# A change to a kernel

A Trainium2 kernel in raw Bass. Each change is traced through the code before it is run; then its result is given, and at the end why.

## The inputs

From the reference program:

~~~python
D_MODEL = 1024
BATCH = 1
SEQ = 256
DEPTH = 2
GRID_W = 64
CTX_LEN = 256
N_HEADS = 8
N_KV_HEADS = 2
HEAD_DIM = 64
GROUP = N_HEADS // N_KV_HEADS
WINDOW = 128
BLOCK = 128
ROPE_BASE = 10000.0
ROPE_FREQS = HEAD_DIM // 4
CONF_W = 256
CONF_K = 31
SC_W = 256
SC_K = 3
FN_W = 256
FN_GROUPS = 4
FN_GROUP_W = FN_W // FN_GROUPS
N_BRANCH = 4
Q_W = N_HEADS * HEAD_DIM
KV_W = N_KV_HEADS * HEAD_DIM
IN_SIZES = (Q_W, KV_W, KV_W, 2 * CONF_W, SC_W, SC_W, SC_W, FN_W, N_BRANCH * D_MODEL)
IN_W = Q_W + 2 * KV_W + 2 * CONF_W + 3 * SC_W + FN_W + N_BRANCH * D_MODEL
D_FF = 2816
FFN_K = 3
EPS = 1e-6
NEG_INF = -1e30
kernel_name = "hybrid_parallel_mixer_dit_block"
_drawn_inputs = setup_inputs
def setup_inputs(seed: int = 0) -> dict:
    key = jax.random.key(seed)
    ks = jax.random.split(key, 25)
    D = D_MODEL
    def nrm(k, shape, s):
        return jax.random.normal(k, shape, jnp.float32) * s
    return {
        "x": nrm(ks[0], (BATCH, SEQ, D), 1.0),
        "c": nrm(ks[1], (BATCH, D), 1.0),
        "ctx": nrm(ks[2], (BATCH, CTX_LEN, D), 1.0),
        "c_ctx": nrm(ks[3], (D,), 1.0),
        "w_ada": nrm(ks[4], (DEPTH, D, 6 * D), 0.5 * D ** -0.5),
        "b_ada": nrm(ks[5], (DEPTH, 6 * D), 0.02),
        "g_mix": 1.0 + nrm(ks[6], (DEPTH, D), 0.02),
        "w_in": nrm(ks[7], (DEPTH, D, IN_W), D ** -0.5),
        "attn_sink": nrm(ks[8], (DEPTH, N_HEADS), 1.0),
        "conf_dw_w": nrm(ks[9], (DEPTH, CONF_K, CONF_W), CONF_K ** -0.5),
        "conf_dw_b": nrm(ks[10], (DEPTH, CONF_W), 0.02),
        "conf_ln_g": 1.0 + nrm(ks[11], (DEPTH, CONF_W), 0.02),
        "conf_ln_b": nrm(ks[12], (DEPTH, CONF_W), 0.02),
        "sc_w": nrm(ks[13], (DEPTH, SC_K, SC_W), SC_K ** -0.5),
        "w_br_attn": nrm(ks[14], (DEPTH, Q_W, D), Q_W ** -0.5),
        "w_br_conf": nrm(ks[15], (DEPTH, CONF_W, D), CONF_W ** -0.5),
        "w_br_sconv": nrm(ks[16], (DEPTH, SC_W, D), SC_W ** -0.5),
        "w_br_fourier": nrm(ks[17], (DEPTH, FN_W, D), FN_W ** -0.5),
        "w_out": nrm(ks[18], (DEPTH, D, D), D ** -0.5),
        "g_ffn": 1.0 + nrm(ks[19], (DEPTH, D), 0.02),
        "w_up": nrm(ks[20], (DEPTH, D, 2 * D_FF), D ** -0.5),
        "ffn_dw_w": nrm(ks[21], (DEPTH, FFN_K, D_FF), FFN_K ** -0.5),
        "ffn_dw_b": nrm(ks[22], (DEPTH, D_FF), 0.02),
        "w_down": nrm(ks[23], (DEPTH, D_FF, D), D_FF ** -0.5),
        "g_final": 1.0 + nrm(ks[24], (D,), 0.02),
    }
def setup_inputs(seed=0):
    import zlib
    import numpy as np
    out = dict(_drawn_inputs(seed))
    spreads = {}
    factors = {'ctx': 3.307,
     'g_mix': 4.827,
     'attn_sink': 8.0,
     'conf_dw_b': 64.0,
     'conf_ln_g': 200.0,
     'conf_ln_b': 200.0,
     'g_ffn': 20.199,
     'ffn_dw_b': 29.533,
     'g_final': 23.077}
    for name, (base, spread) in spreads.items():
        noise = np.random.default_rng([zlib.crc32(name.encode()), seed]).standard_normal(out[name].shape)
        drawn = base * np.exp(spread * noise) if base else spread * noise
        out[name] = __import__('jax').numpy.asarray(drawn.astype(out[name].dtype))
    for name, factor in factors.items():
        out[name] = (out[name] * factor).astype(out[name].dtype)
    return out
~~~

## The kernel

This version passes the check below. Parts that the changes do not touch are left out, as marked.

~~~python
from contextlib import ExitStack
import concourse.bass as bass
from concourse import mybir
F32 = mybir.dt.float32
F32R = mybir.dt.float32r
BF16 = mybir.dt.bfloat16
ALU = mybir.AluOpType
ACT = mybir.ActivationFunctionType
AX = mybir.AxisListType
P = 128
D = 1024
DEPTH = 2
SEQ = 256
CTX = 256
KD = D // P
N_HEADS = 8
HEAD = 64
Q_W, KV_W = 512, 128
CONF_W, CONF_K = 256, 31
SC_W, SC_K = 256, 3
FN_W = 256
D_FF = 2816
HALF_FF = D_FF // 2 // P
EPS = 1e-6
NT = SEQ + CTX
PAD = (CONF_K - 1) // 2
SLOTS = 4
AHEAD = 3
TAPS = 2 * CONF_K
POOL_STEPS = 2 * CONF_K
ADA_A, ADA_B = 16, 32
ADA_L = ADA_A + ADA_B
PHASES = [("in", 18, 8), ("fn", 8, 10), ("sc", 8, 10), ("at", 12, 8), ("cf", 8, 10), ("out", 8, 8),
          ("up0", 22, 8), ("dn0", 8, HALF_FF), ("up1", 22, 8), ("dn1", 8, HALF_FF)]
START, SIZE, LEN = {}, [], {}
for _name, _count, _tiles in PHASES:
    START[_name] = len(SIZE)
    LEN[_name] = _count
# ... lines 39 to 53 stand in the diff
SPLIT_IN_NORM = {0: 0, 2: 1, 4: 2}
FILLS = []
for _n in range(TOTAL):
    FILLS.append(("w", _n))
    if _n - AHEAD in ADA_AT:
        FILLS.append(("ada", ADA_AT[_n - AHEAD]))
PLACE = {_f: _p for _p, _f in enumerate(FILLS)}
def ada_vectors(a):
    return 2 if a < ADA_L or a % ADA_L < 16 else 1
ADA_STEPS, _s = {}, 0
for _kind, _a in FILLS:
    if _kind == "ada":
        _s += ada_vectors(_a)
        ADA_STEPS[_a] = _s
AT_ORDER = [(0, 0), (0, 1), (1, 0), (1, 1), (0, 2), (2, 0), (2, 1), (1, 2), (3, 0), (3, 1), (2, 2), (3, 2)]
VEC, _at = {}, 0
for _name, _n in [("cc", 2 * KD), ("b_ada", DEPTH * ADA_L), ("g_mix", DEPTH * KD), ("g_ffn", DEPTH * KD),
                  ("g_final", KD), ("sink", DEPTH * N_HEADS), ("conf_w", DEPTH * TAPS), ("conf_b", DEPTH * 2),
                  ("ln_g", DEPTH * 2), ("ln_b", DEPTH * 2), ("sc_w", DEPTH * 2 * SC_K),
                  ("ffn_w", DEPTH * 2 * HALF_FF * 3), ("ffn_b", DEPTH * 2 * HALF_FF), ("eps", 1), ("one", 1)]:
    VEC[_name] = _at
    _at += _n
NVEC = _at
MAT, _at = {}, 0
for _name, _n in [("ident", 128), ("mean", 128), ("fold", 32), ("rot", 128), ("chan", 256), ("pos", 1024),
                  ("cos", 256), ("sin", 256)]:
    MAT[_name] = _at
    _at += _n
NMAT = _at
def normed(r, s):
    return (2 * r if r < 4 else 7) + s + 1
class Step:
    def __init__(self, n, idx, i=None):
        self.n, self.idx, self.i = n, idx, i
        self.slot = n % SLOTS
    def up(self, base, per=4):
        return base if self.i is None else base + per * self.i
# ... lines 91 to 94 left out
def walk(eng, layer, name, step, lead=0, skip=0, keep=0):
    first, count = layer * PER_LAYER + START[name], LEN[name]
# ... lines 97 to 101 left out
    for idx in range(lead, min(skip * SLOTS, count)):
# ... lines 103 to 108 left out
    for idx in range(max(lead, groups * SLOTS), count):
        step(Step(first + idx, idx))
def program(nc, io):
    ctx = ExitStack()
    with ctx:
        base = -(-nc.sbuf_base // 32) * 32
        top = [base]
        def at(name, shape, dt, offset):
            return nc.alloc_sbuf_tensor_at(name, [P] + shape, dt, offset=offset)
        def place(name, shape, dt=F32):
# ... lines 119 to 123 left out
            return at(name, shape, dt, offset)
# ... lines 125 to 143 left out
        v = place("v", [NT // P, KV_W])
        glu = place("glu", [2, 2, SEQ + 2 * PAD])
        acc = place("acc", [2, NT])
        t_off = top[0]
        prob2 = place("prob", [2, NT])
        probT = place("probT", [2, NT])
        sqb = place("sqb", [NT])
        sqa = place("sqa", [NT])
        mat = place("mat", [NMAT])
        vec = place("vec", [NVEC])
        csil = place("csil", [KD, 2])
        csil_wide = at("csil_wide", [KD, 32], F32, t_off + 4 * NT * 2)
        mod = place("mod", [2, ADA_L, 2])
        gsc = place("gsc", [2, 2, KD])
        nsink = place("nsink", [DEPTH * N_HEADS])
        small = place("small", [2, 6, 2])
        band = at("band", [3, P], BF16, top[0])
        top[0] += 2 * 3 * P
        root_col = place("root_col", [NT // P])
        ada_part = place("ada_part", [2, P * KD // 32])
        assert top[0] <= nc.sbuf_usable_end, (top[0], nc.sbuf_usable_end)
        mg_hi = at("mg_hi", [KD, NT], F32R, y_off)
        mg_lo = at("mg_lo", [KD, NT], F32R, y_off + 4 * KD * NT)
        assert y_off + 4 * NT * 2 * HALF_FF <= t_off
        hid_hi = at("hid_hi", [HALF_FF, NT], F32R, y_off)
        hid_lo = at("hid_lo", [HALF_FF, NT], F32R, y_off + 4 * HALF_FF * NT)
        x_in = at("x_in", [KD, NT], F32, q_off)
        ada_first = at("ada_first", [FIRST_SLOTS, KD, 2 * P], F32, y_off)
        assert y_off + 4 * FIRST_SLOTS * KD * 2 * P <= q_off + 4 * 5 * NT
        pc = at("pc", [2, NT], F32, y_off + 4 * 16 * NT)
        cx = at("cx", [2, 2, SEQ + 2], F32, y_off + 4 * 18 * NT)
        tmp = [at(f"tmp{b}", [NT], F32, t_off + 4 * NT * b) for b in range(2)]
        sig = [at(f"sig{b}", [NT], F32, t_off + 4 * NT * (2 + b)) for b in range(2)]
        qsig = [q[:, b, :] for b in range(2)]
        gtmp = [at(f"gtmp{b}", [NT], F32, sum_off + 4 * NT * b) for b in range(2)]
        gsig = [at(f"gsig{b}", [NT], F32, sum_off + 4 * NT * (2 + b)) for b in range(2)]
        assert 4 * NT * 4 <= 4 * 2 * KD * P
# ... lines 181 to 186 stand in the diff
            return psA[2 * layer + n % 2]
        def mix_bank(layer, n):
            return psB[1] if layer and n % 2 else psB[3]
        def turn_bank(layer, half):
            return psB[0 if layer else half]
        def score_bank(layer, half):
            return psA[2 - 2 * layer + half]
        def pair_bank(layer, group, half):
            return psA[(2 * layer + 2 * group) % 4 + half]
        def sem(name):
            return ctx.enter_context(nc.semaphore(name))
        raw_full = [sem(f"raw_full{s}") for s in range(SLOTS)]
        first_in = [sem(f"first_in{c}") for c in range(KD)]
        first_mm, first_row, first_turn, first_mod, wide_zero = map(sem, (
            "first_mm", "first_row", "first_turn", "first_mod", "wide_zero"))
        first_sq, first_sum = sem("first_sq"), sem("first_sum")
        mats_late = sem("mats_late")
        x_full = [sem(f"x_full{j}") for j in range(4)]
        mats_in, vecs_in, x_again, stored = map(sem, ("mats_in", "vecs_in", "x_again", "stored"))
        band_in, band_done, gated = map(sem, ("band_in", "band_done", "gated"))
        head_done, rest_done = sem("head_done"), sem("rest_done")
        chunk_done = sem("chunk_done")
        evac = sem("evac")
        ada_acc, reduced = sem("ada_acc"), sem("ada_reduced")
        folded, v_mm, v_done, inv_col, spread, sq_last, half_done, x_half = map(sem, (
            "folded", "v_mm", "v_done", "inv_col", "spread", "sq_last", "half_done", "x_half"))
        tap_pool = sem("tap_pool")
        csil_done, nsink_done, mod_done, gsc_done = map(sem, ("csil_done", "nsink_done", "mod_done", "gsc_done"))
        sq_done, sq_sum, stat, root, inv, ht, h_head, h_rest = map(sem, (
            "sq_done", "sq_sum", "stat", "root", "inv", "ht", "h_head", "h_rest"))
        pads, rot, rope, fc_mm, fc, fn_mm, fn_head, fn_rest = map(sem, (
            "pads", "rot", "rope", "fc_mm", "fc", "fn_mm", "fn_head", "fn_rest"))
        sc_step, sc_head, sc_rest, sigd = map(sem, ("sc_step", "sc_head", "sc_rest", "sigd"))
        s_mm, negm, expd, den, pn, t_mm, pt, o_mm, o_head, o_rest = map(sem, (
            "s_mm", "negm", "expd", "den", "pn", "t_mm", "pt", "o_mm", "o_head", "o_rest"))
        tap, ln_mean, ln_xc, ln_sq, ln_var, ln_root, ln_inv, ln_n, ln_silu, ln_head, ln_rest = map(sem, (
            "tap", "ln_mean", "ln_xc", "ln_sq", "ln_var", "ln_root", "ln_inv", "ln_n", "ln_silu", "ln_head",
# ... lines 224 to 267 left out
        def _(sp):
# ... lines 269 to 292 left out
            for layer in range(DEPTH):
                for name, _, tiles in PHASES:
# ... lines 295 to 309 left out
                    if layer == 0 and name == "cf":
                        sp.wait_ge(chunk_done, START["fn"] + 1)
# ... lines 312 to 314 left out
                        sp.wait_ge(evac, START["at"] + LEN["at"])
# ... lines 316 to 321 left out
        def _(pool):
# ... lines 323 to 326 left out
            for layer in range(DEPTH):
# ... lines 328 to 371 left out
                for idx in range(LEN["sc"]):
                    add(n0 + START["sc"], idx, idx, gtmp[idx % 2])
                for group in range(4):
                    for half in range(2):
                        add(n0 + START["at"], 3 * group + 2, 2 * group + half, (gtmp if group == 0 else tmp)[half])
                for idx in range(LEN["cf"]):
                    add(n0 + START["cf"], idx, idx, tmp[idx % 2])
# ... lines 379 to 390 left out
        def _(pe):
            def product(out, st, tile, hi, lo, first, last):
                w0 = w_hi[:, st.slot, tile * P:(tile + 1) * P]
                w1 = w_lo[:, st.slot, tile * P:(tile + 1) * P]
                pe.matmul(out, w0, hi, start=first, stop=False)
                pe.matmul(out, w0, lo, start=False, stop=False)
                return pe.matmul(out, w1, hi, start=False, stop=last)
            def begin(st):
                pe.wait_ge(rest_done, st.up(st.n + 1))
                if st.n >= SLOTS:
                    pe.wait_ge(evac, st.up(st.n - SLOTS + 1))
            def from_h(st, T, out):
                for kk in range(KD):
                    mm = product(out, st, kk, h_hi[:, kk, 0:T], h_lo[:, kk, 0:T], kk == 0, kk == KD - 1)
                return mm
            def first_product(c):
                pe.wait_ge(first_in[c], 16)
                if c:
                    pe.wait_ge(first_row, c)
                for kk in range(KD):
                    j = kk % 4
                    mm = pe.matmul(psB[1][32 * j:32 * j + 32, 0:2 * P], csil_wide[:, kk, :],
                                   ada_first[:, c % FIRST_SLOTS, kk, :], start=(kk < 4), stop=(kk >= 4))
                mm.then_inc(first_mm, 1)
            def turn_first(c):
                pe.wait_ge(first_row, c + 1)
                if c:
                    pe.wait_ge(first_mod, c)
                for g in range(2):
                    mm = pe.matmul(psB[2][:, 2 * g:2 * g + 2], ada_sum[:, c % 2, g * P:(g + 1) * P],
                                   M("fold", 2), start=True, stop=True)
                mm.then_inc(first_turn, 1)
            def reduce_group(g, bank):
                vs = ada_vectors(8 * g)
                pe.wait_ge(folded, POS[g] + 1)
                for j in range(4):
                    rows = slice(32 * j, 32 * j + 32)
                    out = bank[rows, 0:2 * KD].rearrange("p (v c) -> p v c", v=2)[:, 0:vs, :]
                    part = ada_part[:, 0:vs, :].rearrange("p v (c j) -> p v c j", j=4)[:, :, :, j]
                    mm = pe.matmul(out, M("fold", 32), part, start=True, stop=True)
                mm.then_inc(reduced, 1)
# ... lines 432 to 438 stand in the diff
            def lead(layer, name, T, count, hi, lo, ready, r=None):
                first = layer * PER_LAYER + START[name]
                sts = [Step(first + j, j) for j in range(AHEAD)]
                for st in sts:
                    begin(st)
                splits = [slice(0, T)] if r is None else [slice(SEQ * s, SEQ * (s + 1)) for s in range(T // SEQ)]
                for s, cols in enumerate(splits):
                    for kk in range(count):
                        if r is not None and s == 0 and kk == 3 and norm_streams(r) > 1:
                            spread_inverse(r, 1)
                        pe.wait_ge(ready[0], ready[1] + count * s + kk + 1)
                        for st in sts:
                            mm = product(psA[st.slot][:, cols], st, kk, hi[:, kk, cols], lo[:, kk, cols],
                                         kk == 0, kk == count - 1)
                            if kk == count - 1 and s == len(splits) - 1:
                                mm.then_inc(chunk_done, 1)
            def last_by_stream(st, hi, lo, count):
                begin(st)
                for s, bank in enumerate((psA[st.slot], psB[1])):
                    cols = slice(SEQ * s, SEQ * (s + 1))
                    for kk in range(count):
                        mm = product(bank[:, cols], st, kk, hi[:, kk, cols], lo[:, kk, cols],
                                     kk == 0, kk == count - 1)
                    mm.then_inc(chunk_done if s else half_done, 1)
            def mean_square(r, s):
                if s:
                    pe.wait_ge(root, normed(r, 0))
                for last, squares in enumerate((sqa, sqb)):
                    if last:
                        pe.wait_ge(sq_last, normed(r, s) - 2)
                    else:
                        pe.wait_ge(sq_sum, 6 * r)
                    for b in range(2 * s, 2 * s + 2):
                        mm = pe.matmul(psB[0][:, b:b + 1], squares[:, b * P:(b + 1) * P], M("mean")[:, 0:1],
                                       start=(not last and b == 2 * s), stop=bool(last), skip_group_check=True)
                mm.then_inc(stat, 1)
            def spread_inverse(r, s):
                pe.wait_ge(inv, normed(r, s))
# ... lines 477 to 487 left out
            for b in range(4):
                mm = pe.matmul(psB[0][:, b:b + 1], sqa[:, b * P:(b + 1) * P], M("mean")[:, 0:1], start=True, stop=True)
# ... lines 490 to 514 left out
            for layer in range(DEPTH):
# ... lines 516 to 520 left out
                def fourier_channels():
                    pe.wait_ge(rope, 15 * (layer + 1))
                    pe.wait_ge(v_done, layer + 1)
                    for tb in range(T // P):
                        for c in range(2):
                            mm = pe.matmul(psB[tb][:, c * 256:(c + 1) * 256], f_in(layer, c)[:, tb * P:(tb + 1) * P],
                                           M("chan", 256), start=True, stop=True)
                        mm.then_inc(fc_mm, 1)
                def fourier_positions():
                    pe.wait_ge(fc, fc0 + T // P)
                    for s in range(streams(layer)):
                        for c in range(2):
                            out = psB[2 * s + c][:, 0:SEQ]
# ... lines 534 to 542 left out
                for idx in range(AHEAD if layer else FIRST_LEAD, LEN["in"]):
# ... lines 544 to 565 left out
                    if idx == 7:
                        pe.wait_ge(evac, n0 + 6)
                        for b in range(NT // P):
                            mm = pe.transpose(psB[2][:, b * P:(b + 1) * P], sig[0][:, b * P:(b + 1) * P], M("ident"))
                        mm.then_inc(v_mm, 1)
                    if 6 <= idx < 11:
# ... lines 572 to 578 left out
                        pe.matmul(psB[1 + 2 * (j % 2)][:, 0:SEQ], M("rot"), src, start=True, stop=True)\
# ... lines 580 to 650 left out
                for idx in range(LEN["fn"]):
                    st = Step(n0 + START["fn"] + idx, idx)
# ... lines 653 to 656 left out
                for idx in range(LEN["sc"]):
                    st = Step(n0 + START["sc"] + idx, idx)
# ... lines 659 to 661 left out
                m0 = n0 + START["at"]
                for idx in range(LEN["at"]):
# ... lines 664 to 681 left out
                    else:
# ... lines 683 to 692 left out
                        for half in range(2):
                            for c in range(4):
                                mm = product(psB[2 * (group % 2) + half][:, 0:T], st, 4 * half + c,
                                             y_hi[:, 4 + c, 0:T], y_lo[:, 4 + c, 0:T], c == 0, c == 3)
                        mm.then_inc(chunk_done, 1)
                    if idx == 4:
                        pe.wait_ge(tap, CONF_K * (layer + 1))
                        pe.wait_ge(tap_pool, POOL_STEPS * (layer + 1))
                        for c in range(2):
                            mm = pe.matmul(psB[2][:, 0:T], M("mean"), acc[:, c, 0:T], start=(c == 0), stop=(c == 1))
                        mm.then_inc(ln_mean, 1)
                    if idx == 6:
                        pe.wait_ge(ln_sq, 2 * layer + 2)
                        pe.wait_ge(evac, m0 + 3)
                        for c, sq in enumerate((sqb, sqa)):
                            mm = pe.matmul(psB[0][:, 0:T], M("mean"), sq[:, 0:T], start=(c == 0), stop=(c == 1))
                        mm.then_inc(ln_var, 1)
                for idx in range(LEN["cf"]):
                    st = Step(n0 + START["cf"] + idx, idx)
# ... lines 712 to 714 left out
                    merge(st, yc_hi, yc_lo, 2, None, psB[st.n % 2], [(ln_rest, 2 * layer + 2)])
# ... lines 716 to 729 left out
                for f in range(2):
# ... lines 731 to 735 left out
                    straight = LEN["up0"] if layer == 0 else 0
                    if f == 0:
                        lead(layer, "up0", T, KD, h_hi, h_lo, (h_rest, 16 * (2 * layer + 1)),
                             2 * layer + 1)
                        walk(pe, layer, "up0", lift, lead=AHEAD, skip=straight)
                    else:
                        walk(pe, layer, "up1", lift, skip=straight)
# ... lines 743 to 758 left out
        def _(act):
# ... lines 760 to 768 left out
            def size(st, layer, name):
                return SIZE[START[name]] if st.i is not None else SIZE[(st.n + AHEAD) % PER_LAYER]
# ... lines 771 to 787 left out
            def norm_root(r):
                for s in range(norm_streams(r)):
                    act.wait_ge(stat, normed(r, s))
                    act.activation(root_col[:, 2 * s:2 * s + 2], psB[0][:, 2 * s:2 * s + 2], ACT.Sqrt,
# ... lines 792 to 820 left out
            act.activation(root_col[:, :], psB[0][:, 0:4], ACT.Sqrt, bias=V("eps", 0)).then_inc(root, 2)
            for ahead in range(2):
                head(Step(ahead - AHEAD, 0), 8)
            for c in range(KD):
# ... lines 825 to 829 left out
                act.activation(ada_sum[:, c % 2, 0:2 * P], psB[1][:, 0:2 * P], ACT.Copy).then_inc(first_row, 1)
# ... lines 831 to 835 left out
            for layer in range(DEPTH):
# ... lines 837 to 840 left out
                for idx in range(LEN["in"]):
# ... lines 842 to 851 left out
                    if idx == 14:
                        for tb in range(T // P):
                            act.wait_ge(fc_mm, fc0 + tb + 1)
                            act.activation(f_mid(layer, tb), psB[tb][:, :].rearrange("p (c n) -> p c n", c=2),
                                           ACT.Copy).then_inc(fc, 1)
                    if idx == 16:
                        for j in range(2 * streams(layer)):
                            s, c = divmod(j, 2)
                            act.wait_ge(fn_mm, fc0 + j + 1)
                            act.activation(y_hi[:, c, s * SEQ:(s + 1) * SEQ], psB[j][:, 0:SEQ], ACT.Copy)\
# ... lines 862 to 877 left out
                    if half == 1:
                        act.wait_ge(negm, 4 * b + 4)
                        act.activation(small[:, b % 2, 3, :], small[:, b % 2, 5, :], ACT.Exp).then_inc(expd, 1)
                def share(k):
                    b = b0 + k
                    for half in range(2):
                        act.wait_ge(den, 2 * b + 2)
                        act.activation(prob2[:, half, 0:wide(layer, k)], prob2[:, half, 0:wide(layer, k)], ACT.Copy,
                                       scale=small[:, b % 2, 4, half:half + 1]).then_inc(pn, 1)
                def turned(k, half):
                    b = b0 + k
                    act.wait_ge(t_mm, 2 * b + half + 1)
                    if b:
                        act.wait_ge(o_mm, b)
                    act.activation(probT[:, half, 0:wide(layer, k)], turn_bank(layer, half)[:, 0:wide(layer, k)], ACT.Copy)\
                        .then_inc(pt, 1)
                def attended(k):
                    s, qi, t = un[k]
                    c0 = SEQ * s + P * qi
                    act.wait_ge(o_mm, b0 + k + 1)
                    act.activation(y_hi[:, 4 + t, c0:c0 + P], out_bank[:, 0:P], ACT.Copy)\
                        .then_inc(o_head, 1)
                def attend(place):
                    k = at_place(layer, place, LATE[layer]["value"])
                    if k is not None:
                        attended(k)
                    for k, half in halves_at(layer, place, LATE[layer]["turn"]):
                        turned(k, half)
                    for k, half in halves_at(layer, place, 0):
                        weigh(k, half)
                def attend_late(place):
                    k = at_place(layer, place, LATE[layer]["turn"])
                    if k is not None:
                        share(k)
                def gate(name, b, place=None):
                    def step(st):
                        if place is not None:
                            attend_late(place)
# ... lines 916 to 921 stand in the diff
                            attend(place)
                        if name == "fn" and st.idx in (4, 5):
                            c = st.idx - 4
                            act.wait_ge(sc_step, 12 * layer + 6 * (c + 1))
                            act.activation(y_hi[:, 2 + c, 0:T], pc[:, c, 0:T], ACT.Copy).then_inc(sc_head, 1)
                        if name == "cf" and st.idx > 0:
                            merged_head(st.idx - 1)
                    return step
                def merged_head(o):
                    act.wait_ge(m_sum, 24 * layer + 16 + o + 1)
                    act.activation(mg_hi[:, o, 0:T], branch_sum(layer, o), ACT.Copy, scale=0.5).then_inc(m_head, 1)
                for idx in range(LEN["fn"]):
                    gate("fn", 0, idx)(Step(n0 + START["fn"] + idx, idx))
                for idx in range(LEN["sc"]):
                    gate("sc", 1, 8 + idx)(Step(n0 + START["sc"] + idx, idx))
                m0 = n0 + START["at"]
                for idx in range(LEN["at"]):
                    st = Step(m0 + idx, idx)
                    group, part = AT_ORDER[idx]
                    attend_late(16 + idx)
                    head(st, size(st, layer, "at"))
                    if idx == 5:
                        for c, sq in enumerate((sqb, sqa)):
                            act.wait_ge(ln_xc, 2 * layer + c + 1)
                            act.activation(sq[:, 0:T], acc[:, c, 0:T], ACT.Square).then_inc(ln_sq, 1)
                    if idx == 7:
                        act.wait_ge(ln_var, layer + 1)
                        act.activation(sqb[:, 0:T], psB[0][:, 0:T], ACT.Sqrt, bias=V("eps", 0),
                                       scale=float(D // CONF_W)).then_inc(ln_root, 1)
                    if idx == 8:
                        for c in range(2):
                            act.wait_ge(ln_n, 2 * layer + c + 1)
                            act.activation(acc[:, c, 0:T], acc[:, c, 0:T], ACT.Silu, bias=V("ln_b", 2 * layer + c),
                                           scale=V("ln_g", 2 * layer + c)).then_inc(ln_silu, 1)
                        for c in range(2):
                            act.wait_ge(ln_silu, 2 * layer + c + 1)
                            act.activation(yc_hi[:, c, 0:T], acc[:, c, 0:T], ACT.Copy).then_inc(ln_head, 1)
                    if part < 2:
# ... lines 960 to 966 left out
                for idx in range(LEN["cf"]):
                    gate("cf", 3)(Step(n0 + START["cf"] + idx, idx))
# ... lines 969 to 978 left out
                for idx in range(LEN["out"]):
                    squares("out", 2 * layer + 1)(Step(n0 + START["out"] + idx, idx))
                norm(layer, 1)
                for f in range(2):
# ... lines 983 to 1001 left out
                    walk(act, layer, f"up{f}", lift, skip=1 if layer else LEN["up0"], keep=AHEAD)
                    hidden_head(n0 + START[f"dn{f}"], HALF_FF - 1, (HALF_FF - 1) % 2)
                    if f == 0:
                        walk(act, layer, "dn0", lambda st: head(st, size(st, layer, "dn0")), keep=AHEAD)
                    else:
                        for idx in range(LEN["dn1"]):
                            squares("dn1", 2 * layer + 2)(Step(n0 + START["dn1"] + idx, idx))
            norm_root(2 * DEPTH)
        @block.vector
        def _(dve):
# ... lines 1012 to 1019 left out
            def size(st, name):
                return SIZE[START[name]] if st.i is not None else SIZE[(st.n + AHEAD) % PER_LAYER]
            def ada_step(a):
                p, g, kk = PLACE[("ada", a)], a // 8, a % 8
                dve.wait_ge(raw_full[p % SLOTS], 16 * (p // SLOTS + 1))
                if kk == 0 and POS[g] == 0:
                    dve.wait_ge(first_turn, KD)
                elif kk == 0:
                    dve.wait_ge(folded, POS[g])
                else:
                    dve.wait_ge(ada_acc, ADA_STEPS[a] - ada_vectors(a))
                for vv in range(ada_vectors(a)):
                    w, dst, c = raw[:, p % SLOTS, 0:KD * P], ada_sum[:, vv, :], csil[:, kk, vv:vv + 1]
                    if kk == 0:
                        op = dve.tensor_scalar(dst, w, c, None, ALU.mult)
                    else:
                        op = dve.scalar_tensor_tensor(dst, w, c, dst, ALU.mult, ALU.add)
                    op.then_inc(ada_acc, 1)
                if kk == KD - 1:
                    dve.wait_ge(ada_acc, ADA_STEPS[a])
                    if POS[g]:
                        dve.wait_ge(reduced, POS[g])
                    ada_fold(g, 0)
            def ada_fold(g, vv):
                op = dve.tensor_reduce(ada_part[:, vv, :], ada_sum[:, vv, :].rearrange("p (b k) -> p b k", k=32),
                                       AX.X, ALU.add, apply_transpose=True)
                if vv == ada_vectors(8 * g) - 1:
                    op.then_inc(folded, 1)
            def read_mod(g, bank):
                dve.wait_ge(reduced, POS[g] + 1)
                layer, c0 = g // 6, KD * (g % 6)
                b = VEC["b_ada"] + KD * g
                vs = ada_vectors(8 * g)
                ps = bank[:, 0:2 * KD].rearrange("p (v c) -> p v c", v=2)
                for vv in range(vs):
                    op = dve.tensor_tensor(mod[:, layer, c0:c0 + KD, vv], ps[:, vv, :], vec[:, b:b + KD], ALU.add)
                op.then_inc(mod_done, 1)
                if g % 6 in (1, 4):
                    dve.wait_ge(mod_done, POS[g] + 1)
                    which = g % 6 // 3
                    gv = VEC["g_mix" if which == 0 else "g_ffn"] + KD * layer
                    for vv in range(2):
                        if vv < vs:
                            op = dve.scalar_tensor_tensor(gsc[:, which, vv, :], mod[:, layer, c0:c0 + KD, vv],
                                                          1.0, vec[:, gv:gv + KD], ALU.add, ALU.mult)
                    op.then_inc(gsc_done, 1)
# ... lines 1066 to 1072 stand in the diff
                        ada_step(ADA_AT[st.n])
            def add_square(count, T):
                r, o = divmod(count, 8)
                if 0 < o < 7:
                    dve.wait_ge(sq_done, 7 * (r - 1) + o + 1)
                    if o > 1:
                        dve.wait_ge(sq_sum, 6 * (r - 1) + o - 1)
                    dve.tensor_tensor(sqa[:, 0:T], sqa[:, 0:T], sqb[:, 0:T], ALU.add).then_inc(sq_sum, 1)
            def inverse_root(r, s):
                dve.wait_ge(root, normed(r, s))
                dve.reciprocal(root_col[:, 2 * s:2 * s + 2], root_col[:, 2 * s:2 * s + 2]).then_inc(inv_col, 1)
                dve.wait_ge(inv_col, normed(r, s))
                for b in range(2 * s, 2 * s + 2):
                    op = dve.tensor_scalar(sqb[:, b * P:(b + 1) * P], M("ident"), root_col[:, b:b + 1], float(D),
                                           ALU.mult, ALU.mult)
                op.then_inc(inv, 1)
            def query(st):
                T = SEQ * streams(st.n // PER_LAYER)
                dve.wait_ge(chunk_done, st.n + 1)
                dve.tensor_copy(q[:, st.idx, 0:T], psA[st.slot][:, 0:T]).then_inc(evac, 1)
            def norm(layer, which):
                r = 2 * layer + which
                if r:
                    inverse_root(r, 0)
                dve.wait_ge(gsc_done, r)
                for s in range(norm_streams(r)):
                    h0 = 16 * r + KD * s
                    cols = slice(s * SEQ, (s + 1) * SEQ)
                    dve.wait_ge(spread, normed(r, s))
                    for kk in range(KD + 1):
                        if r == 2 and s == 1 and kk in SPLIT_IN_NORM:
                            if kk:
                                query(Step(PER_LAYER + SPLIT_IN_NORM[kk] - 1, SPLIT_IN_NORM[kk] - 1))
                            rest(Step(PER_LAYER + SPLIT_IN_NORM[kk], SPLIT_IN_NORM[kk]), SIZE[AHEAD])
                        if kk < KD:
                            if kk >= 2:
                                dve.wait_ge(h_rest, h0 + kk - 1)
                            dve.scalar_tensor_tensor(tmp[kk % 2][:, cols], X[:, kk, cols],
# ... lines 1111 to 1144 left out
            for c in range(KD):
                dve.wait_ge(first_turn, c + 1)
                dve.tensor_scalar(mod[:, 0, c, :], psB[2][:, 0:2], V("b_ada", c), None, ALU.add)
                dve.tensor_scalar(gsc[:, 0, :, c], psB[2][:, 2:4], first_bias[:, c:c + 1], V("g_mix", c),
                                  ALU.add, ALU.mult).then_inc(first_mod, 1)
                dve.wait_ge(first_mod, c + 1)
                if c >= 2:
                    dve.wait_ge(h_rest, 2 * (c - 1))
                for s in range(2):
                    cols = slice(s * SEQ, (s + 1) * SEQ)
                    dve.scalar_tensor_tensor(tmp[c % 2][:, cols], X[:, c, cols], gsc[:, 0, s, c:c + 1],
                                             spread_bank[s][:, cols], ALU.mult, ALU.mult).then_inc(ht, 1)
                for s in range(2):
                    cols = slice(s * SEQ, (s + 1) * SEQ)
                    dve.wait_ge(h_head, 2 * c + s + 1)
                    dve.scalar_tensor_tensor(h_lo[:, c, cols], tmp[c % 2][:, cols], mod[:, 0, c, s:s + 1],
                                             h_hi[:, c, cols].bitcast(F32), ALU.add, ALU.subtract).then_inc(h_rest, 1)
                if c < 2:
                    rest(Step(c + 2 - AHEAD, 0), 8)
            for layer in range(DEPTH):
                n0 = layer * PER_LAYER
                S = streams(layer)
                T = SEQ * S
                if layer:
                    norm(layer, 0)
                dve.wait_ge(pads, 2 * (layer + 1))
                for idx in range(LEN["in"]):
                    st = Step(n0 + idx, idx)
                    if st.n and not (layer and idx in SPLIT_IN_NORM.values()):
                        rest(st, size(st, "in"))
                    ps = psA[st.slot]
                    if idx < 4:
                        if not (layer and idx + 1 in SPLIT_IN_NORM.values()):
                            query(st)
                            ada_behind(st)
                        continue
                    if idx == 16:
                        for j in range(2 * S):
                            s, c = divmod(j, 2)
                            dve.wait_ge(fn_head, 4 * layer + j + 1)
                            dve.tensor_tensor(y_lo[:, c, s * SEQ:(s + 1) * SEQ], psB[j][:, 0:SEQ],
# ... lines 1186 to 1191 stand in the diff
                        dve.tensor_copy(k_all[:, :], ps[:, :]).then_inc(evac, 1)
                    elif idx == 5:
                        dve.tensor_copy(sig[0][:, :], ps[:, :]).then_inc(evac, 1)
                    elif idx < 8:
                        dve.tensor_copy(f_in(layer, idx - 6), ps[:, 0:T]).then_inc(evac, 1)
                    elif idx in (8, 10):
                        dve.tensor_copy(pc[:, (idx - 8) // 2, 0:T], ps[:, 0:T]).then_inc(evac, 1)
                    elif idx in (9, 11):
                        c = (idx - 9) // 2
                        dve.wait_ge(evac, st.n)
                        dve.tensor_tensor(cx[:, c, 0:S, 1:1 + SEQ], both(ps[:, 0:T], T), both(pc[:, c, 0:T], T),
                                          ALU.mult).then_inc(evac, 1)
                    elif idx in (12, 13):
                        dve.tensor_copy(pb(layer, idx - 12), ps[:, 0:T]).then_inc(evac, 1)
                    else:
                        c = (idx - 15) // 2
                        dve.wait_ge(sigd, 34 * layer + c + 1)
                        dve.tensor_tensor(glu[:, c, 0:S, PAD:PAD + SEQ], both(ps[:, 0:T], T),
                                          both(sig[c][:, 0:T], T), ALU.mult).then_inc(evac, 2)
                    if idx == 8:
                        dve.wait_ge(v_mm, layer + 1)
                        dve.tensor_copy(v[:, :, :].rearrange("p b n -> p (b n)"), psB[2][:, :]).then_inc(v_done, 1)
                    if 6 <= idx < 11:
                        j = idx - 6
                        dst = q[:, j, 0:SEQ] if j < 4 else k_all[:, 0:SEQ]
                        r = 15 * layer + 3 * j
                        dve.wait_ge(rot, 5 * layer + j + 1)
                        if j >= 2:
                            dve.wait_ge(rope, r - 3)
                        dve.tensor_tensor(tmp[j % 2][:, 0:SEQ], psB[1 + 2 * (j % 2)][:, 0:SEQ], M("sin", SEQ),
                                          ALU.mult).then_inc(rope, 1)
                        dve.tensor_tensor(dst, dst, M("cos", SEQ), ALU.mult).then_inc(rope, 1)
                        dve.wait_ge(rope, r + 2)
                        dve.tensor_tensor(dst, dst, tmp[j % 2][:, 0:SEQ], ALU.add).then_inc(rope, 1)
                    ada_behind(st)
                def conv_tap(j):
                    w = V("conf_w", TAPS * layer + j)
# ... lines 1229 to 1264 left out
                def branch(name, b, place=None):
                    def step(st):
                        rest(st, size(st, name))
                        if name == "cf" and st.idx > 0:
# ... lines 1269 to 1286 left out
                        ps = (psB[st.n % 2] if b == 3 else mix_bank(layer, st.n))[:, 0:T]
# ... lines 1288 to 1297 left out
                        if name == "fn" and o in (5, 6):
# ... lines 1299 to 1302 left out
                        if layer == 0:
                            ada_behind(st)
# ... lines 1305 to 1309 left out
                for idx in range(LEN["fn"]):
                    branch("fn", 0, idx)(Step(n0 + START["fn"] + idx, idx))
                for idx in range(LEN["sc"]):
                    branch("sc", 1, 8 + idx)(Step(n0 + START["sc"] + idx, idx))
                m0 = n0 + START["at"]
                for idx in range(LEN["at"]):
                    st = Step(m0 + idx, idx)
                    group, part = AT_ORDER[idx]
                    rest(st, size(st, "at"))
# ... lines 1319 to 1333 left out
                    if part == 2:
                        for half in range(2):
# ... lines 1336 to 1343 left out
                            op = dve.scalar_tensor_tensor(t[:, 0:T], sg[:, 0:T], 1.0,
                                                          psB[2 * (group % 2) + half][:, 0:T], ALU.add, ALU.mult)
                        op.then_inc(evac, 3)
                    if idx == 4:
                        dve.wait_ge(ln_mean, layer + 1)
                        for c in range(2):
                            dve.scalar_tensor_tensor(acc[:, c, 0:T], psB[2][:, 0:T], -float(D // CONF_W),
                                                     acc[:, c, 0:T], ALU.mult, ALU.add).then_inc(ln_xc, 1)
                    if layer == 0:
                        if idx == 5:
                            dve.wait_ge(m_sum, 10)
                        ada_behind(st)
                for idx in range(LEN["cf"]):
                    branch("cf", 3)(Step(n0 + START["cf"] + idx, idx))
                merged_rest(KD - 1)
                def residual(name, which, r, ada_col):
                    def step(st):
# ... lines 1361 to 1369 left out
                        for s in range(S):
                            bank = psA[st.slot]
                            if by_stream and s == 1:
                                op.then_inc(x_half, 1)
                                dve.wait_ge(chunk_done, st.n + 1)
                                bank = psB[1]
# ... lines 1376 to 1386 left out
                        if layer == 0:
                            ada_behind(st)
# ... lines 1389 to 1391 left out
                for idx in range(LEN["out"]):
                    residual("out", 1, 2 * layer + 1, 16)(Step(n0 + START["out"] + idx, idx))
                add_square(8 * (2 * layer + 1) + 7, T)
                norm(layer, 1)
                for f in range(2):
                    p0 = HALF_FF * (2 * layer + f)
                    def lift(st):
# ... lines 1399 to 1418 left out
                        if layer == 0:
                            ada_behind(st)
                    walk(dve, layer, f"up{f}", lift, skip=1 if layer else LEN["up0"], keep=AHEAD)
# ... lines 1422 to 1424 left out
                    else:
                        for idx in range(LEN[name]):
                            residual(name, 1, 2 * layer + 2, 40)(Step(n0 + START[name] + idx, idx))
# ... lines 1428 to 1468 left out
def kernel(**inputs):
# ... lines 1470 to 1510 left out
    for layer in range(DEPTH):
        w = a["w_in"][layer]
        at = np.cumsum([0, Q_W, KV_W, KV_W, 2 * CONF_W, SC_W, SC_W, SC_W, FN_W])
        wq, wk, wv, wcf, wb, wc, wx, wf = (tiles(w[:, s:e]) for s, e in zip(at[:-1], at[1:]))
        wq = tiles(w[:, heads])
        gates = tiles(w[:, at[-1]:]).reshape(4, KD, KD, P, P)
# ... lines 1517 to 1520 left out
        for name, b in (("fn", 3), ("sc", 2), ("cf", 1)):
# ... lines 1522 to 1537 left out
~~~

## The check

Each version is built for the chip and then run in the instruction-level simulator with its race detector on. The run must end, and the outputs must be finite and agree with the reference within bounds. A version can fail by a data race, a semaphore race, a deadlock, NaN or inf, wrong values, a read of memory that it has not written, or a refusal by the build. The simulator fills memory that was never written with NaN and refuses most reads of bytes that still belong to an earlier tile.

## Change 1, to the kernel above

~~~diff
--- before.py
+++ after.py
@@ -39,15 +39,15 @@
     SIZE += [_tiles] * _count
 PER_LAYER = len(SIZE)
 TOTAL = DEPTH * PER_LAYER
-ADA_START = {2: START["in"] + 2, 3: START["at"] + 5, 4: START["at"] + 13}
-for _g in range(5, 12):
-    ADA_START[_g] = START["up0"] + 8 * (_g - 5)
+ADA_START = {2: START["in"] + 1, 3: START["in"] + 9, 4: START["at"] + 5, 5: START["at"] + 13,
+             8: START["up0"] + 2, 9: START["up0"] + 10, 6: START["dn0"],
+             7: START["up1"], 10: START["up1"] + 8, 11: START["up1"] + 16}
 ORDER = sorted(ADA_START, key=ADA_START.get)
 FIRST_SLOTS = 6
 FIRST_LEAD = AHEAD + 1
 FIRST_LAG = [0, 0, 1, 2]
 POS = {_g: _p for _p, _g in enumerate(ORDER)}
-REDUCE = {START["out"] + 4 if _g == 4 else ADA_START[_g] + 10 + (3 <= _g < 8): _g for _g in ADA_START}
+REDUCE = {ADA_START[_g] + 10 + (4 <= _g < 8): _g for _g in ADA_START}
 ADA_END = {ADA_START[_g] + 8: _g for _g in ADA_START}
 ADA_AT = {ADA_START[_g] + _k: 8 * _g + _k for _g in ADA_START for _k in range(8)}
 assert len(ADA_AT) == DEPTH * ADA_L - ADA_A and max(REDUCE) < PER_LAYER - 1
@@ -181,6 +181,8 @@
         y_out = at("y_out", [KD, SEQ], F32, h_off)
         psA = [ctx.enter_context(nc.psum_tensor(f"psA{b}", [P, 512], F32)) for b in range(4)]
         psB = [ctx.enter_context(nc.psum_tensor(f"psB{b}", [P, 512], F32)) for b in range(4)]
+        def reduce_bank(n):
+            return psB[n % 2 + (2 if START["cf"] <= n < START["out"] else 0)]
         spread_bank = [psB[3], psB[0]]
         out_bank = psB[2]
         def gate_bank(layer, n):
@@ -432,7 +434,7 @@
             def reduce_in_front(st):
                 if st.i is None and st.n in REDUCE:
                     pe.wait_ge(evac, st.n - SLOTS + 1)
-                    reduce_group(REDUCE[st.n], psB[st.n % 2])
+                    reduce_group(REDUCE[st.n], reduce_bank(st.n))
             def reduction_read(st, late=0):
                 if st.i is None and st.n - late in REDUCE:
                     pe.wait_ge(mod_done, POS[REDUCE[st.n - late]] + 1)
@@ -916,6 +918,8 @@
                         head(st, size(st, layer, name))
                         act.wait_ge(gated, 24 * layer + 8 * (b - (b == 3)) + st.idx + 1)
                         act.wait_ge(evac, st.n - (st.idx > 0))
+                        if layer == 0 and name == "fn" and st.idx < 2:
+                            act.wait_ge(folded, POS[3] + 1)
                         sg = (sig if b == 3 else gsig)[st.n % 2]
                         act.activation(sg[:, 0:T], gate_bank(layer, st.n)[:, 0:T], ACT.Tanh, scale=0.5).then_inc(sigd, 1)
                         if place is not None:
@@ -1066,7 +1070,7 @@
             def ada_behind(st):
                 if st.i is None:
                     if st.n + 1 in REDUCE:
-                        read_mod(REDUCE[st.n + 1], psB[(st.n + 1) % 2])
+                        read_mod(REDUCE[st.n + 1], reduce_bank(st.n + 1))
                     if st.n in ADA_END and ada_vectors(8 * ADA_END[st.n]) == 2:
                         ada_fold(ADA_END[st.n], 1)
                     if st.n in ADA_AT:
@@ -1186,6 +1190,8 @@
                                               y_hi[:, c, s * SEQ:(s + 1) * SEQ].bitcast(F32), ALU.subtract)\
                                 .then_inc(fn_rest, 1)
                     if idx in (14, 16):
+                        if layer == 0:
+                            ada_behind(st)
                         continue
                     dve.wait_ge(chunk_done, st.n + 1)
                     if idx == 4:
~~~

### Trace

1. Hunks in the diff's order.
- `ADA_START`, `REDUCE`: steps at which modulation group g is filled, accumulated, folded, reduced and read; touches the `raw` ring, `ada_sum`, `ada_part`, a psB bank, `folded`, `reduced`, `mod_done`, `gsc_done`.
- `reduce_bank(n)`: psB[n%2], plus 2 inside cf.
- `reduce_in_front`: PE writes that bank.
- ACT `gate`: for layer 0, fn idx 0 and 1, a wait on `folded`.
- `ada_behind`: DVE reads that bank.
- DVE "in" idx 14 and 16: `ada_behind(st)` before `continue`.

2. Numbers. Phase starts: in 0, fn 18, sc 26, at 34, cf 46, out 54, up0 62, dn0 84, up1 92, dn1 114; PER_LAYER 122. New starts: g2:1, g3:9, g4:39, g5:47, g8:64, g9:72, g6:84, g7:92, g10:100, g11:108. ORDER is 2,3,4,5,8,9,6,7,10,11.
REDUCE keys: 11 (g2), 19 (g3), 50 (g4), 58 (g5), 74 (g8), 82 (g9), 95 (g6), 103 (g7), 110 (g10), 118 (g11). ADA_AT has 10 × 8 = 80 distinct keys, and 2·48 − 16 = 80; the largest REDUCE key, 118, is below 121. The assert holds.

3. Do the counts still follow the order? `dve.wait_ge(folded, POS[g])` for g3 at n=9 needs one fold. `ada_behind` at n=9 first runs `ada_fold(2, 1)`, which increments `folded`, then `ada_step`. Before g3's last fold at n=16, `reduced` must reach 1, supplied by PE in front of 11. Middle: g9 (POS 5) folds at 79 and needs the fifth reduction, at 74. Last: g11 (POS 9) folds at 115 and needs the ninth, at 110. All precede; no cycle appears here.

4. `gsc_done` is counted by norm as `dve.wait_ge(gsc_done, r)`. The producers are g%6 in (1,4): g4 read at 49, g7 at 102, g10 at 109, in that order. Norms r = 1, 2, 3 come after 54, at layer 1's start and later. Group 8 and 9 ahead of 6 and 7 do not change this count. Closed.

5. Are g3's steps at 14 and 16 run at all? g3 occupies n=9..16, and idx 14 and 16 reached `continue`. The added `ada_behind(st)` supplies kk=5 and kk=7. `rest(st, ...)` has run before it, matching FILLS, where w n+3 precedes the ada tile of n. Group 2's steps at 1..3 pass through the `idx < 4` branch. Closed for the consumer side; the release waits of `sp` are left out.

6. `ada_sum` against `gsig`/`gtmp`. `assert 4 * NT * 4 <= 4 * 2 * KD * P` and `sum_off` indicate that these four tiles share the accumulator's two rows: gsig would lie on row 1. Group 3's row 1 is folded at n=17, and ACT writes gsig at n=18. ACT now waits `folded >= POS[3] + 1 = 2`, met by `ada_fold(3, 1)` at DVE step 17, which needs nothing from fn. idx 0 and 1 cover both gsig buffers. DVE's gtmp writes follow the folds too: `read_mod` in DVE step 18, ahead of them, waits `reduced`, which PE raises behind its wait `folded >= 2`. Group 4 starts at n=39, behind `dve.wait_ge(m_sum, 10)`. Closed.

7. Bank at n=50: psB[2]. The last printed user is at idx 11, (3,2): group 3 writes psB[2] and psB[3] at n=45. `reduce_in_front` waits `evac >= 50 - 4 + 1 = 47`, covering step 45's read. cf's own merges use psB[n%2]. Closed.

8. Bank at n=11: psB[1], where the earlier REDUCE key 12 gave psB[0]. Who else holds psB[1] in "in"? PE's rotation writes `psB[1 + 2 * (j % 2)][:, 0:SEQ]` with j = idx − 6: banks 1, 3, 1, 3, 1 for idx 6..10. The last, j=4 at idx 10, is in psB[1].
DVE reads it at step 10: after `chunk_done >= 11` and the pc copy, `dve.wait_ge(rot, 5 * layer + j + 1)` (5), then `tensor_tensor(tmp[0], psB[1][:, 0:SEQ], M("sin"))`, incrementing `rope` to 13.

9. Is PE's reduction held until that read? The waits in front of step 11 are:
- `pe.wait_ge(evac, st.n - SLOTS + 1)` = 8, met after DVE step 7;
- `pe.wait_ge(folded, POS[2] + 1)` = 1, met by the fold at ADA_END 9, in DVE step 9;
- `begin`'s `rest_done >= 12`, the split made at DVE step 8, and again evac 8.
None reaches DVE step 10. `reduce_group` then writes `bank[rows, 0:2 * KD]`, columns 0 to 15 of all four quadrants, with start=True. These are the columns DVE reads as k's rotation product.

10. Does `read_mod` order them? It runs in DVE step 10's `ada_behind`, after the rope read, and waits `reduced`. That orders the reduction before its own read, not the rope read before the reduction. PE's queue order only puts rotation j=4 ahead of the reduction. DVE can reach its read only after step 10's products, just when PE is free to go on to step 11's reduction. The Trainium skill's PSUM page says a TensorE write and a VectorE access to one bank and quadrant at once is a collision, without arbitration. The printed wait on all ropes, `pe.wait_ge(rope, 15 * (layer + 1))`, is in `fourier_channels`, whose call is left out, as are lines 544 to 565 of PE's loop. Only a wait there in front of the reduction would close it.

11. n=19: psB[1] again. Fourier results in psB[0..3] are read at idx 16: DVE's subtraction waits `fn_head`, so ACT's copy is over too, and `folded >= 2` comes from DVE step 17. That side closes. `turn_bank(0, 1)` is also psB[1]; the place of the first turn and the call of `reduction_read` are left out.

12. n=58 keeps psB[0], as key 58 had before. At 74, 82, 95, 103, 110 and 118 the psB users of up and dn are mostly left out, so nothing is concluded there.

13. Weighing: the sequence counts, the idx 14/16 steps and the gsig alias hold. The first fault met is at n=11: the reduction of group 2 overwrites psB[1] while DVE's read of the last rotation product is unordered against it. No printed wait separates them, so the race detector should report that bank before any value is compared. The remaining doubt is an unseen rope wait in PE's loop. The forecast is a data race.

Verdict before the run: it fails with a data race (chance of passing: 24 in 100).

### Result

The version failed with a data race.

~~~text
PsumBankConflict: PSUM bank conflict (core 0): DVE READ(psB1) and the earlier PE WRITE(psB1) both use PSUM bank 5, partitions 0-31, and nothing orders them: the earlier instruction is PE instruction #362 and engine DVE is only synchronized with PE instructions through #361.
Prior Instruction I-1988 :  PE Matmult wait:S[folded]>=1 out=[dt.float32@psB1_set:[[512, 32], [1, 16]]] in=[dt.float32@ada_part_79_set:[[64, 128], [4, 16]], dt.float32@mat_69_set+256:[[2208, 128], [1, 32]]] start_tensor_calc=True stop_tensor_calc=True tile_size=(128, 32) tile_position=(0, 0) 
Current Instruction I-11436 : DVE TensorTensor wait:S[rope]>=9 out=[dt.float32@tmp0_88_set:[[512, 128], [1, 256]]] in=[dt.float32@psB1_set:[[512, 128], [1, 256]], dt.float32@mat_69_set+1952:[[2208, 128], [1, 256]]] op=AluOpType.mult  update:S[rope]++1
~~~

## Trying a fix

Steps 8 to 10 found this fault. I-1988 is the first matmul of group 2's reduction, into psB1 columns 0 to 15; I-11436 is DVE's last rotation read, j=4, whose `rope` wait is 12 - 3 = 9. `reduce_bank(11)` chose that bank; a free bank removes the overlap.

~~~diff
--- before.py
+++ after.py
@@ -183,4 +183,6 @@
         psB = [ctx.enter_context(nc.psum_tensor(f"psB{b}", [P, 512], F32)) for b in range(4)]
         def reduce_bank(n):
+            if n < START["fn"]:
+                return psB[0]
             return psB[n % 2 + (2 if START["cf"] <= n < START["out"] else 0)]
         spread_bank = [psB[3], psB[0]]
~~~

At n=11 both PE and DVE now use psB[0], which no rotation or value transpose touches; its spread reads end before DVE step 7, which PE awaits. PE's Fourier channels write it next, as they did after the old reduction at 12, and their wait for `mod_done` is unseen. The reductions at 19 beside the turned weights, and at 95 to 118, may hide a second fault. No count or space changes. Passing is somewhat more likely than not. Chance of passing: 60 in 100.

The patched version passed the check.

The patched version passed, as forecast; it was not run on a chip. The patch cures the fault: group 2's reduction leaves the bank of the rotations, with no added wait and no part of the change given up. That the Fourier channels follow the read of `psB[0]` was a guess at left-out lines; the pass shows no conflict there, but not which wait orders them.

## Why change 1 failed

Two engines that touch one PSUM bank and quadrant must be ordered, whatever the columns; the rule is in the message and in the Trainium skill's PSUM page. In the starting kernel key 12 gave `psB[0]`, while the rotations use `psB[1]` and `psB[3]`. A wait protected these lines too: group 2's last fold ran in DVE step 10's `ada_behind`, behind the last rope read, and the reduction waits for `folded`. The change moved the reduction to `psB[1]` and that fold to step 9, ahead of the read, so both protections went.

A run on a chip could go wrong as well: by the same page an overlap raises `PSUM_COLLISION` with wrong reads, and a reduction that lands first overwrites columns the rope read needs.

The trace in hindsight. The forecast of a data race was right. Steps 8 to 10 decided it and hold. One detail of step 3 is wrong: the fold at n=16 is group 3's first, of row 0; its last, of row 1, is at n=17, as step 6 says. The wait on `reduced` stands ahead of both, so the conclusion of step 3 holds. Step 10 left open a rope wait in the unprinted part of PE's loop; the message shows nothing orders the pair. Steps 5, 11 and 12 rested partly on left-out lines. The patched version keeps n=19 on `psB[1]` and leaves the fills, the `gsig` wait and the later banks as they were; it passed the check, which settles those doubts for the simulator only.

To carry over. When a schedule change moves a PSUM write to another step or bank, list the other users of the bank it then uses around that step. Check again, since the producers of its waits may have moved too, that the writer's waits reach the last access of the users before it, and that the users after it wait for the write and its read.
